# A change to a kernel

A Trainium2 kernel in Tile. Each change is traced through the code before it is run; then its result is given, and at the end why.

## The inputs

From the reference program:

~~~python
D_MODEL = 2048
BATCH = 1
SEQ = 512
DEPTH = 1
CHUNK = 64
D_SSM = D_MODEL
SSM_HEAD_DIM = 64
SSM_HEADS = D_SSM // SSM_HEAD_DIM
SSM_GROUPS = 8
HEADS_PER_GROUP = SSM_HEADS // SSM_GROUPS
D_STATE = 128
SSM_CONV = 4
D_XBC = D_SSM + 2 * SSM_GROUPS * D_STATE
NORM_GROUPS = 8
D_CONV = D_MODEL
CONV_GROUPS = 32
CONFORMER_KERNEL = 31
D_MIX = D_SSM + D_CONV
SPLITS = [D_SSM, D_SSM + D_XBC, D_SSM + D_XBC + SSM_HEADS,
          D_SSM + D_XBC + SSM_HEADS + D_CONV, D_SSM + D_XBC + SSM_HEADS + 2 * D_CONV]
D_IN = D_SSM + D_XBC + SSM_HEADS + 3 * D_CONV
EPS = 1e-5
kernel_name = "hybrid_ssd_conformer_conv_trunk"
_first_inputs = setup_inputs
_narrow_inputs = setup_inputs
~~~

The reference program's inputs, by name, type and shape:

~~~text
x: float32 [1, 512, 2048]
norm_w: float32 [1, 2048]
w_in: float32 [1, 2048, 12320]
ssm_conv_w: float32 [1, 4, 4096]
ssm_conv_b: float32 [1, 4096]
dt_bias: float32 [1, 32]
a_log: float32 [1, 32]
d_skip: float32 [1, 32]
ssm_norm_w: float32 [1, 2048]
conf_conv_w: float32 [1, 31, 2048]
conf_conv_b: float32 [1, 2048]
ln_w: float32 [1, 2048]
ln_b: float32 [1, 2048]
w_out: float32 [1, 4096, 2048]
final_norm_w: float32 [2048]
~~~

## The kernel

This version passes the check below. Parts that the changes do not touch are left out, as marked.

~~~python
# ... lines 1 to 7 stand in the diff
from concourse._compat import with_exitstack
F32 = mybir.dt.float32
F16 = mybir.dt.float16
BF16 = mybir.dt.bfloat16
I32 = mybir.dt.int32
AF = mybir.ActivationFunctionType
ALU = mybir.AluOpType
PSUM = bass.MemoryType.PSUM
DRAM = bass.MemoryType.DRAM
P = 128
S = 512
D = 2048
KT = D // P
TT = S // P
NH = 32
NG = 8
HG = NH // NG
GC = D // NG
KC = 31
EPS = 1e-5
PAIRS = (4, 2, 2, 2, 2, 2, 2, 0)
ITEM_NS, POST_NS, SLACK_NS = 10360.0, 1200.0, 1000.0
class Split:
    def __init__(self, hi, lo, inv):
        self.hi, self.lo, self.inv = hi, lo, inv
    def cols(self, a, b):
        return self.hi[:, a:b], self.lo[:, a:b]
class Vector:
    def __init__(self, nc):
        self.nc, self.ns = nc, 0.0
    def __getattr__(self, name):
        op = getattr(self.nc.vector, name)
        def call(out, *a, **k):
# ... lines 41 to 47 stand in the diff
    def __init__(self, ctx, tc, t, out):
        self.ctx, self.tc, self.nc, self.t, self.out = ctx, tc, tc.nc, t, out
        self.v = Vector(tc.nc)
        pool = self.pool
        self.const = pool("const", 1)
        self.raw = pool("raw", 3)
        self.wsp = pool("wsp", 3)
        self.big = pool("big", 1)
        self.mix = pool("mix", 1)
# ... lines 57 to 67 stand in the diff
        return self.tiny.tile([P, n], dtype, name=name)
    def th(self):
        return self.wk.tile([P, S], F32, name="th", bufs=3)
    def rsqrt(self, a, x, b):
        v = self.v
        v.tensor_single_scalar(b.bitcast(I32), x.bitcast(I32), 1, op=ALU.logical_shift_right)
        v.tensor_scalar(a.bitcast(I32), b.bitcast(I32), -1.0, float(0x5F3759DF), op0=ALU.mult, op1=ALU.add)
        for _ in range(3):
            v.scalar_tensor_tensor(b, a, -0.5, x, op0=ALU.mult, op1=ALU.mult)
# ... lines 77 to 103 stand in the diff
    def low(self, lo, x, sc, hi):
        self.v.scalar_tensor_tensor(lo, x, sc, hi, op0=ALU.mult, op1=ALU.subtract)
    def mm(self, out, pairs):
        n = len(pairs)
        for i, (l, r) in enumerate(pairs):
            for j, (a, b) in enumerate(((l[0], r[0]), (l[0], r[1]), (l[1], r[0]))):
                self.nc.tensor.matmul(out, a, b, start=(i == 0 and j == 0), stop=(i == n - 1 and j == 2))
    def ut(self, k, a=0, b=S):
        return self.u[0][:, k, a:b], self.u[1][:, k, a:b]
    def load(self, i):
        if i != self.n_loaded or i >= len(self.items):
            return
        self.n_loaded += 1
        it = self.items[i]
        it["raw"] = []
        for ap in it["w"]:
            w = self.raw.tile([P, 2048], F32, name="raw")[:, :ap.shape[1]]
            self.nc.sync.dma_start(w, ap)
            it["raw"].append(w)
    def squares(self, i):
# ... lines 124 to 142 stand in the diff
            for w, hi in zip(it["raw"], it["hi"]):
                self.nc.scalar.activation(hi, w, AF.Copy, scale=it["sc"])
    def lows(self, i):
        if i >= len(self.items):
            return
        it = self.items[i]
        it["parts"] = []
        for w, hi in zip(it["raw"], it["hi"]):
# ... lines 151 to 167 stand in the diff
                next(chain)
            except StopIteration:
                self.taps.remove(chain)
    def fill_to(self, ns):
        while self.taps and self.v.ns < ns:
            self.fill()
    def conv31(self, ct, gl, taps):
        v = self.v
        c = self.cc_tile(ct)
        self.nc.scalar.activation(c, gl, AF.Identity, scale=taps[:, KC - 1:KC], bias=self.conf_b[:, ct:ct + 1])
        yield
        for d in range(1, KC):
            v.scalar_tensor_tensor(c[:, d:], gl[:, :S - d], taps[:, KC - 1 - d:KC - d], c[:, d:],
                                   op0=ALU.mult, op1=ALU.add)
# ... lines 182 to 212 stand in the diff
                                pattern=[[1, P]], channel_multiplier=-1)
        self.mask = c.tile([P, P], F32, name="mask")
# ... lines 215 to 299 stand in the diff
        yield
    def head_tables(self, it):
        nc, c, v = self.nc, self.const, self.v
        sh = [P, TT, NH]
        bc = lambda row: row.unsqueeze(1).broadcast_to(sh)
        flat = lambda x: x.rearrange("p t h -> p (t h)")
# ... lines 306 to 333 stand in the diff
        v.tensor_copy(flat(self.cum), got[0][:, 0:P])
        v.tensor_copy(flat(tot), got[0][:, P:2 * P])
        self.dth, self.dcd, self.expa, self.dtot = T("dth"), T("dcd"), T("expa"), T("dtot")
        v.tensor_tensor(raw, tot, self.cum, op=ALU.subtract)
        nc.scalar.activation(raw, raw, AF.Exp)
# ... lines 339 to 348 stand in the diff
            v.tensor_scalar_mul(h, w, 0.5)
            self.half_ln.append(h)
        def turn():
            pt = self.ps.tile([P, S], F32, name="ps")
            for i in range(TT):
                nc.tensor.transpose(pt[:NH, i * P:(i + 1) * P], self.cum[:, i, :], self.ident)
# ... lines 355 to 368 stand in the diff
            for d in (1, 2, 3):
                v.scalar_tensor_tensor(acc[:, d:], ps[:, :S - d], taps[:, 3 - d:4 - d], acc[:, d:],
                                       op0=ALU.mult, op1=ALU.add)
                if d < 3:
                    self.fill(1)
            yield
            th = self.th()
            nc.scalar.activation(th, acc, AF.Tanh, scale=0.5)
            yield
            v.scalar_tensor_tensor(acc, th, 1.0, acc, op0=ALU.add, op1=ALU.mult)
            self.group[name] = acc
# ... lines 380 to 386 stand in the diff
            self.nc.scalar.activation(ths[j], it["ps"][j], AF.Tanh, scale=hz)
        yield
        yield
        for j in range(2):
            self.v.scalar_tensor_tensor(z[:, 2 * j:2 * j + 2, :].rearrange("p t c -> p (t c)"), ths[j], 1.0,
                                        it["ps"][j], op0=ALU.add, op1=ALU.mult)
# ... lines 393 to 407 stand in the diff
            return
            yield
        return take
    def ssd(self, g):
        nc, wk, v, gr = self.nc, self.wk, self.v, self.group
        x0, x1, bT, cT = gr["x0"], gr["x1"], gr["bT"], gr["cT"]
        hs = slice(g * HG, (g + 1) * HG)
        y = wk.tile([P, TT, GC], F32, name="y")
        ss = self.small("yss", TT)
        v4 = lambda ap: ap.rearrange("p (h c) -> p h c", h=HG)
        hb = lambda tab: tab.unsqueeze(2).broadcast_to([P, HG, GC // HG])
        cs = lambda c: slice(c * P, (c + 1) * P)
        st = {}
        def rows(c):
# ... lines 422 to 424 left out
        def first(c):
            pt = self.ps.tile([P, S], F32, name="ps")
# ... lines 427 to 436 left out
                v.scalar_tensor_tensor(m[:, h, :], st["rows"][:, h, :], self.cum[:, c, hh:hh + 1], self.mask,
                                       op0=ALU.subtract, op1=ALU.min)
# ... lines 439 to 453 left out
            st["py"] = py = self.ps.tile([P, S], F32, name="ps")
# ... lines 455 to 462 left out
        def after_second(c):
# ... lines 464 to 480 left out
            z, hz = gr["z"]
            v.scalar_tensor_tensor(yc, yc, hz, z[:, c, :], op0=ALU.mult, op1=ALU.mult)
            junk = wk.tile([P, GC], F32, name="yo").bitcast(BF16)
# ... lines 484 to 486 left out
        for c in range(TT):
# ... lines 488 to 490 left out
            def both(c=c):
                second(c)
                if c < TT - 1:
                    first(c + 1)
            yield both
        after_second(TT - 1)
        ms = self.small("yms", TT)
        v.tensor_scalar(ms, ss, 1.0 / GC, EPS, op0=ALU.mult, op1=ALU.add)
# ... lines 499 to 504 stand in the diff
                ps = self.ps.tile([P, S], F32, name="ps")
                for c in range(TT):
                    nc.tensor.transpose(ps[:, cs(c)], y[:, c, j * P:(j + 1) * P], self.ident)
                st["out"].append(ps)
        yield turn
        for j, ps in enumerate(st["out"]):
            kt = g * 2 + j
            m = self.mixed[kt // 4]
# ... lines 513 to 544 stand in the diff
            nc.scalar.activation(lv, c, AF.Identity, scale=self.ln_w[:, ct:ct + 1], bias=self.ln_b[:, ct:ct + 1])
            nc.scalar.activation(tv, c, AF.Tanh, scale=self.half_ln[0][:, ct:ct + 1],
                                 bias=self.half_ln[1][:, ct:ct + 1])
            v.scalar_tensor_tensor(tg, tg, 1.0, it["ps"], op0=ALU.add, op1=ALU.mult)
            yield
# ... lines 550 to 558 stand in the diff
        if p == 0:
            hi = wk.tile([P, 4 * S], F16, name="z")
            lo = wk.tile([P, 4 * S], F16, name="y")
# ... lines 562 to 573 stand in the diff
                self.start_output()
# ... lines 575 to 589 stand in the diff
        self.acc = [self.big.tile([P, 2, D], F32, name=f"big{i}") for i in range(2)]
        for i in range(TT):
            nc.sync.dma_start(self.row(i), self.t["x"][i * P:(i + 1) * P, :])
        self.oss = self.const.tile([P, TT, 4], F32, name="oss")
    def row(self, i):
        return self.acc[i // 2][:, i % 2, :]
    def take_out(self, d, p):
# ... lines 597 to 604 stand in the diff
            for i in range(TT):
                row = self.row(i)[:, ds]
                v.scalar_tensor_tensor(row, it["ps"][i], sc, row, op0=ALU.mult, op1=ALU.add)
                if p == 7:
                    junk = self.wk.tile([P, GC], F32, name="yo").bitcast(BF16)
                    nc.scalar.activation(junk, row, AF.Square, accum_out=self.oss[:, i, d:d + 1])
                if p == 7 and d == 3:
                    self.finish(i)
            if d > 0 and p == 0:
                for i in range(TT):
                    row = self.row(i)[:, (d - 1) * S:d * S]
                    v.tensor_tensor(row, row, self.fw[:, (d - 1) * S:d * S], op=ALU.mult)
            if d == 3 and p == 0:
                self.part = self.const.tile([P, TT], F32, name="part")
                v.tensor_tensor(self.part, self.oss[:, :, 0], self.oss[:, :, 1], op=ALU.add)
                v.tensor_tensor(self.part, self.part, self.oss[:, :, 2], op=ALU.add)
                v.tensor_scalar(self.part, self.part, 1.0 / D, EPS, op0=ALU.mult, op1=ALU.add)
            return
            yield
# ... lines 624 to 630 stand in the diff
        nc.scalar.activation(row[:, :2 * S], row[:, :2 * S], AF.Copy, scale=r)
        nc.scalar.dma_start(out[:, :2 * S], row[:, :2 * S])
        v.scalar_tensor_tensor(row[:, 3 * S:], row[:, 3 * S:], r, self.fw[:, 3 * S:], op0=ALU.mult, op1=ALU.mult)
        v.tensor_scalar_mul(row[:, 2 * S:3 * S], row[:, 2 * S:3 * S], r)
        nc.sync.dma_start(out[:, 2 * S:], row[:, 2 * S:])
# ... lines 636 to 679 stand in the diff
            next(take, None)
            self.high(i + 1)
            next(take, None)
# ... lines 683 to 710 stand in the diff
            pass
# ... lines 712 to 714 left out
def _layout(inp):
    a = {k: np.asarray(v) for k, v in inp.items()}
    c = np.ascontiguousarray
    w = a["w_in"][0].reshape(KT, P, -1)
    cols = lambda lo, n: w[:, :, lo:lo + n]
    def blocks(lo, n):
        b = cols(lo, n * P).reshape(KT, P, n, P)
        return b.transpose(2, 1, 0, 3).reshape(n, P, KT * P)
# ... lines 723 to 755 left out
~~~

## The check

Each version is built for the chip and then run in the instruction-level simulator with its race detector on. The run must end, and the outputs must be finite and agree with the reference within bounds. A version can fail by a data race, a semaphore race, a deadlock, NaN or inf, wrong values, a read of memory that it has not written, or a refusal by the build. The simulator fills memory that was never written with NaN and refuses most reads of bytes that still belong to an earlier tile. Tile gives a tile its slot at its first write; tiles of one tag take their slots in the order in which the code first writes them, while other ready work may be reordered; a deadlock over slots is found when the kernel is built.

## Change 1, to the kernel above

~~~diff
--- before.py
+++ after.py
@@ -1,7 +1,6 @@
 from contextlib import ExitStack
 import numpy as np
 import concourse.bass as bass
-import concourse.bass_isa as bass_isa
 import concourse.tile as tile
 from concourse import mybir
 from concourse.masks import make_identity
@@ -41,7 +40,7 @@
             n = 1
             for x in out.shape[1:]:
                 n *= x
-            self.ns += 110.0 + n * 1.05
+            self.ns += (110.0 if n > P else 200.0) + n * 1.05
             return op(out, *a, **k)
         return call
 class Kernel:
@@ -57,11 +56,12 @@
         self.ccp = pool("ccp", 4)
         self.wk = pool("wk", 1)
         self.tiny = pool("tiny", 4)
-        self.pp = pool("pp", 4, space=PSUM)
+        self.pp = pool("pp", 3, space=PSUM)
         self.ps = pool("ps", 3, space=PSUM)
         self.pst = pool("pst", 1, space=PSUM)
+        self.pk = pool("pk", 1, space=PSUM)
         self.dram = pool("dram", 1, space=DRAM)
-        self.posts, self.taps, self.turn, self.pe_later = [], [], 0, []
+        self.posts, self.taps, self.turn, self.pe_queue = [], [], 0, []
     def pool(self, name, bufs, **kw):
         return self.ctx.enter_context(self.tc.tile_pool(name=name, bufs=bufs, **kw))
     def small(self, name, n=1, dtype=F32):
@@ -77,27 +77,38 @@
             v.tensor_tensor(b, b, a, op=ALU.mult)
             v.scalar_tensor_tensor(a, b, 1.5, a, op0=ALU.add, op1=ALU.mult)
         return a
-    def rsqrt1(self, x):
+    def rsqrt_steps(self, x):
         v = self.v
         a, b, h = self.small("rs_a"), self.small("rs_b"), self.small("rs_h")
         v.tensor_single_scalar(b.bitcast(I32), x.bitcast(I32), 1, op=ALU.logical_shift_right)
         v.tensor_scalar_mul(h, x, -0.5)
+        yield
         v.tensor_scalar(a.bitcast(I32), b.bitcast(I32), -1.0, float(0x5F3759DF), op0=ALU.mult, op1=ALU.add)
         for _ in range(3):
+            yield
             v.tensor_scalar(b, a, a, h, op0=ALU.mult, op1=ALU.mult)
+            yield
             v.tensor_scalar(a, b, 1.5, a, op0=ALU.add, op1=ALU.mult)
+        yield
         return a
-    def peak(self, s):
-        m = self.small("sc_m")
-        self.nc.gpsimd.partition_all_reduce(m, s, P, bass_isa.ReduceOp.max)
-        self.nc.gpsimd.tensor_scalar_max(m, m, 2.0 ** -100)
-        return m
+    def rsqrt1(self, x):
+        steps = self.rsqrt_steps(x)
+        while True:
+            try:
+                next(steps)
+            except StopIteration as end:
+                return end.value
+    def total(self, sums):
+        ps = self.pk.tile([P, 1], F32, name="pk")
+        for i, x in enumerate(sums):
+            self.nc.tensor.matmul(ps, self.ones16, x.bitcast(BF16)[:, 1:2], start=(i == 0), stop=(i == len(sums) - 1))
+        return ps
     def scales(self, m, bound=0, keep=None):
         g = self.nc.gpsimd
         e = self.small("sc_e", 1, I32)
         self.v.tensor_scalar(e, m.bitcast(I32), 1, 0x7F800000, op0=ALU.logical_shift_right, op1=ALU.bitwise_and)
-        sc = self.small("sc_s", 1, I32)
-        g.tensor_scalar(sc, e, -1.0, float((205 - bound) << 23), op0=ALU.mult, op1=ALU.add)
+        sc = self.const.tile([P, 1], I32, name=keep + "_s") if keep else self.small("sc_s", 1, I32)
+        self.v.tensor_scalar(sc, e, -1.0, float((205 - bound) << 23), op0=ALU.mult, op1=ALU.add)
         inv = self.const.tile([P, 1], I32, name=keep) if keep else self.small("sc_i", 1, I32)
         g.tensor_scalar(inv, e, 1.0, float((49 + bound) << 23), op0=ALU.mult, op1=ALU.add)
         return sc.bitcast(F32), inv.bitcast(F32)
@@ -124,19 +135,21 @@
         if i >= len(self.items):
             return
         it = self.items[i]
-        it["hi"], total = [], None
+        it["hi"], it["sq"] = [], []
         for k, w in enumerate(it["raw"]):
             hi = self.wsp.tile([P, 2048], F16, name="w_h", bufs=4)[:, :w.shape[1]]
             s = self.small(f"sq{k}")
             self.nc.scalar.activation(hi.bitcast(BF16), w, AF.Square, accum_out=s)
-            if total is not None:
-                self.nc.gpsimd.tensor_tensor(s, s, total, op=ALU.add)
-            total = s
             it["hi"].append(hi)
-        it["peak"] = self.peak(total)
+            it["sq"].append(s)
+    def totals(self, i):
+        if i < len(self.items):
+            self.items[i]["total"] = self.total(self.items[i]["sq"])
     def scale(self, i):
         if i < len(self.items):
-            self.items[i]["sc"], self.items[i]["inv"] = self.scales(self.items[i]["peak"])
+            it = self.items[i]
+            it["sc"], it["inv"] = self.scales(it["total"])
+            it["undo"] = it["ready"](it)
     def high(self, i):
         if i < len(self.items):
             it = self.items[i]
@@ -151,17 +164,30 @@
             lo = self.wsp.tile([P, 2048], F16, name="w_l", bufs=3)[:, :w.shape[1]]
             self.low(lo, w, it["sc"], hi)
             it["parts"].append(Split(hi, lo, it["inv"]))
-    def inv_of(self, it, factor=None):
-        x = self.small("inv" if factor is None else f"inv{factor}")
-        if factor is None:
-            self.nc.gpsimd.tensor_tensor(x, it["inv"], self.u_inv, op=ALU.mult)
-        else:
+    def undo(self, *factors, name="inv"):
+        def ready(it):
+            got = []
+            for i, f in enumerate(factors):
+                x = self.small(f"{name}{i}")
+                self.nc.gpsimd.tensor_scalar(x, it["inv"], self.u_inv, f, op0=ALU.mult, op1=ALU.mult)
+                got.append(x)
+            return got
+        return ready
+    def undo_taps(self, taps, factor, name):
+        def ready(it):
+            x = self.small("inv_t")
             self.nc.gpsimd.tensor_scalar(x, it["inv"], self.u_inv, factor, op0=ALU.mult, op1=ALU.mult)
-        return x
+            w = taps()
+            t = self.wk.tile([P, w.shape[-1]], F32, name=name, bufs=4)
+            self.nc.gpsimd.tensor_scalar_mul(t, w, x)
+            return t
+        return ready
     def fill(self, n=1):
         for _ in range(n):
             if not self.taps:
                 return
+            if len(self.taps) == 1:
+                self.v.ns += 120.0
             chain = self.taps[self.turn % min(2, len(self.taps))]
             self.turn += 1
             try:
@@ -182,31 +208,22 @@
             if d < KC - 1:
                 yield
         self.n_conv += 1
-        first, last = self.n_conv == 1, self.n_conv == KT
-        self.pe_later.append(lambda: self.nc.tensor.matmul(self.lnps, self.ones, c, start=first, stop=last))
+        if self.n_conv == 1:
+            self.lnsum = self.wk.tile([P, S], F32, name="mu")
+            self.nc.gpsimd.tensor_copy(self.lnsum, c)
+        else:
+            self.nc.gpsimd.tensor_tensor(self.lnsum, self.lnsum, c, op=ALU.add)
     def cc_tile(self, ct):
         return self.cc[ct // 4][:, (ct % 4) * S:(ct % 4 + 1) * S]
     def constants(self):
         nc, t, c = self.nc, self.t, self.const
         self.ident = c.tile([P, P], F32, name="ident")
         make_identity(nc, self.ident)
-        def load(name, shape):
-            x = c.tile(shape, F32, name="c_" + name)
-            nc.gpsimd.dma_start(x, t[name])
-            return x
-        self.norm_w = load("norm_w", [P, KT])
-        self.snw = load("ssm_norm_w", [P, KT])
-        rows = c.tile([P, 3, NH], F32, name="rows")
-        nc.gpsimd.dma_start(rows, t["head_rows"].partition_broadcast(P))
-        self.dt_bias, self.a_log, self.d_skip = (rows[:, i, :] for i in range(3))
-        self.conf_w = load("conf_w", [P, KT, KC])
-        self.conf_b = load("conf_b", [P, KT])
-        self.conv4_w = load("conv4_w", [P, 32, 4])
-        self.conv4_b = load("conv4_b", [P, 32])
-        self.ln_w = load("ln_w", [P, KT])
-        self.ln_b = load("ln_b", [P, KT])
+        self.norm_w = self.constant("norm_w", [P, KT], nc.scalar)
         self.ones = c.tile([P, P], F32, name="ones")
         nc.gpsimd.memset(self.ones, 1.0)
+        self.ones16 = c.tile([P, P], BF16, name="ones16")
+        nc.vector.memset(self.ones16, 1.0)
         self.tri = self.wk.tile([P, GC], F32, name="xdt", bufs=2)[:, :P]
         nc.gpsimd.memset(self.tri, 1.0)
         nc.gpsimd.affine_select(out=self.tri, in_=self.tri, compare_op=ALU.is_ge, fill=0.0, base=0,
@@ -215,85 +232,157 @@
         nc.gpsimd.memset(self.mask, 0.0)
         nc.gpsimd.affine_select(out=self.mask, in_=self.mask, compare_op=ALU.is_ge, fill=-30000.0, base=0,
                                 pattern=[[1, P]], channel_multiplier=-1)
-    def norm_scales(self):
+    def constant(self, name, shape, eng):
+        x = self.const.tile(shape, F32, name="c_" + name)
+        eng.dma_start(x, self.t[name])
+        return x
+    def more_constants(self):
+        nc = self.nc
+        load = lambda name, shape: self.constant(name, shape, nc.gpsimd)
+        rows = self.const.tile([P, 3, NH], F32, name="rows")
+        nc.gpsimd.dma_start(rows, self.t["head_rows"].partition_broadcast(P))
+        self.dt_bias, self.a_log, self.d_skip = (rows[:, i, :] for i in range(3))
+        self.conf_w = load("conf_w", [P, KT, KC])
+        self.conf_b = load("conf_b", [P, KT])
+        self.conv4_w = load("conv4_w", [P, 32, 4])
+        self.conv4_b = load("conv4_b", [P, 32])
+        self.ln_w = load("ln_w", [P, KT])
+        self.ln_b = load("ln_b", [P, KT])
+        self.snw = load("ssm_norm_w", [P, KT])
+    def squares_of(self, w, name):
         c = self.const
-        j = c.tile([P, 2, KT], F32, name="sqj")
-        s = c.tile([P, 2], F32, name="sqs")
-        got = []
-        for i, (w, bound) in enumerate(((self.norm_w, 6), (self.snw, 4))):
-            self.nc.scalar.activation(j[:, i], w, AF.Square, accum_out=s[:, i:i + 1])
-            sc, inv = self.scales(self.peak(s[:, i:i + 1]), bound, f"inv_n{i}")
-            ws = c.tile([P, KT], F32, name=f"ws{i}")
-            self.v.tensor_scalar_mul(ws, w, sc)
-            got.append((ws, inv))
-        (self.norm_ws, self.u_inv), (self.snws, self.y_inv) = got
+        j, s = c.tile([P, KT], F32, name=name + "_j"), c.tile([P, 1], F32, name=name + "_q")
+        self.nc.scalar.activation(j, w, AF.Square, accum_out=s)
+        return s
+    def norm_scale(self, w, total, bound, name):
+        sc, inv = self.scales(total, bound, name)
+        ws = self.const.tile([P, KT], F32, name=name + "_w")
+        self.nc.gpsimd.tensor_scalar_mul(ws, w, sc)
+        return ws, inv
     def input_norm(self):
-        nc, v = self.nc, self.v
+        nc, v, H = self.nc, self.v, S // 2
         self.u = [self.big.tile([P, KT, S], F16, name=f"big{i}") for i in range(2)]
-        xs, rows, ss = [], [], self.const.tile([P, TT], F32, name="ss")
+        ss = self.const.tile([P, TT, 2], F32, name="ss")
         diag = self.wk.tile([P, TT, P], F32, name="m", bufs=2)
+        half = lambda q: slice(q * D // 2, (q + 1) * D // 2)
+        xs = []
+        self.load(0)
         for i in range(TT):
             x = self.ccp.tile([P, D], F32, name="cc")
-            for q, eng in enumerate((nc.sync, nc.scalar)):
-                eng.dma_start(x[:, q * 1024:(q + 1) * 1024], self.t["x"][i * P:(i + 1) * P, q * 1024:(q + 1) * 1024])
+            for q, eng in enumerate((nc.scalar, nc.sync)):
+                eng.dma_start(x[:, half(q)], self.t["x"][i * P:(i + 1) * P, half(q)])
             xs.append(x)
-            if i == 1:
-                self.load(0)
         self.load(1)
         self.load(2)
-        for i, x in enumerate(xs):
+        self.more_constants()
+        def squares(i, q):
             junk = self.mix.tile([P, D], F16, name="mixh0")
-            nc.scalar.activation(junk.bitcast(BF16), x, AF.Square, accum_out=ss[:, i:i + 1])
+            nc.scalar.activation(junk[:, half(q)].bitcast(BF16), xs[i][:, half(q)], AF.Square,
+                                 accum_out=ss[:, i, q:q + 1])
+        def rstd(i):
             ms = self.small("msq")
-            v.tensor_scalar(ms, ss[:, i:i + 1], 1.0 / D, EPS, op0=ALU.mult, op1=ALU.add)
-            v.tensor_scalar_mul(diag[:, i, :], self.ident, self.rsqrt1(ms))
-            rows.append((x, diag[:, i, :]))
-            if i == 0:
-                self.norm_scales()
-            if i == 1:
-                self.squares(0)
-            if i == 2:
-                self.scale(0)
-                self.high(0)
-                self.lows(0)
-        early = 7
-        banks = [(self.pp if k % 2 == 0 else self.ps).tile([P, S], F32, name="pp" if k % 2 == 0 else "ps")
-                 for k in range(early)]
-        def turn(ps, k, i):
-            x, dg = rows[i]
-            nc.tensor.matmul(ps[:, i * P:(i + 1) * P], x[:, k * P:(k + 1) * P], dg, start=True, stop=True)
-        for i in range(TT - 1):
-            for k in range(early):
-                turn(banks[k], k, i)
-        for k in range(KT):
-            if k < early:
-                ps = banks[k]
-                turn(ps, k, TT - 1)
-            else:
-                ps = (self.pp if k % 2 == 0 else self.ps).tile([P, S], F32, name="pp" if k % 2 == 0 else "ps")
-                for i in range(TT):
-                    turn(ps, k, i)
-            hi, lo = self.ut(k)
-            nc.scalar.activation(hi, ps, AF.Copy, scale=self.norm_ws[:, k:k + 1])
-            self.low(lo, ps, self.norm_ws[:, k:k + 1], hi)
-            if k == KT // 2:
+            v.tensor_tensor(ms, ss[:, i, 0:1], ss[:, i, 1:2], op=ALU.add)
+            yield
+            v.tensor_scalar(ms, ms, 1.0 / D, EPS, op0=ALU.mult, op1=ALU.add)
+            yield
+            r = yield from self.rsqrt_steps(ms)
+            v.tensor_scalar_mul(diag[:, i, :], self.ident, r)
+        pools = ((self.pp, "pp"), (self.ps, "ps"), (self.pp, "pp"), (self.ps, "ps"), (self.ps, "ps"),
+                 (self.pst, "pst"))
+        banks = [pool.tile([P, S], F32, name=name) for pool, name in pools]
+        room, steps = 2 * len(banks), 2 * KT
+        def place(n):
+            b, j = n % len(banks), n // len(banks) % 2
+            return banks[b][:, j * H:(j + 1) * H]
+        def turn(n, i):
+            h, k = divmod(n, KT)
+            nc.tensor.matmul(place(n)[:, i * P:(i + 1) * P], xs[2 * h + i][:, k * P:(k + 1) * P],
+                             diag[:, 2 * h + i, :], start=True, stop=True)
+        self.norm_squares = self.squares_of(self.norm_w, "nw")
+        total = self.total([self.norm_squares])
+        self.squares(0)
+        self.totals(0)
+        self.norm_ws, self.u_inv = self.norm_scale(self.norm_w, total, 6, "nw")
+        self.scale(0)
+        squares(0, 0)
+        squares(0, 1)
+        self.high(0)
+        squares(1, 0)
+        squares(1, 1)
+        for _ in rstd(0):
+            pass
+        for n in range(room):
+            turn(n, 0)
+        self.lows(0)
+        for _ in rstd(1):
+            pass
+        for n in range(room):
+            turn(n, 1)
+        squares(2, 0)
+        squares(2, 1)
+        it = self.items[0]
+        it["ps"] = self.pp.tile([P, S], F32, name="pp")
+        turned, chains = room, [rstd(2)]
+        for n in range(steps):
+            h, k = divmod(n, KT)
+            cols = slice(h * H, (h + 1) * H)
+            hi, lo = self.ut(k, h * H, (h + 1) * H)
+            nc.scalar.activation(hi, place(n), AF.Copy, scale=self.norm_ws[:, k:k + 1])
+            self.low(lo, place(n), self.norm_ws[:, k:k + 1], hi)
+            for _ in range(2):
+                chains = [c for c in chains if next(c, self) is not self]
+            if n in (1, 3):
+                squares(3, n // 2)
+            if n == 3:
+                chains.append(rstd(3))
+            self.project_tile(it, k, h * H, (h + 1) * H)
+            for _ in range(2):
+                if turned < min(n + room + 1, steps) and (turned < KT or n > 3 and not chains):
+                    turn(turned, 0)
+                    turn(turned, 1)
+                    turned += 1
+            if n == 12:
                 self.squares(1)
+            if n == 14:
+                self.totals(1)
+            if n == 22:
+                self.scale(1)
+                self.high(1)
+                self.lows(1)
+                self.load(3)
+            if n == 24:
+                self.squares(2)
+            if n == 30:
+                self.totals(2)
+    def flush(self):
+        for go in self.pe_queue:
+            go()
+        self.pe_queue = []
+    def project_tile(self, it, k, lo=0, hi=S):
+        l, r = it["parts"][0].cols(k * P, (k + 1) * P), self.ut(k, lo, hi)
+        for j, (a, b) in enumerate(((l[0], r[0]), (l[1], r[0]), (l[0], r[1]))):
+            self.nc.tensor.matmul(it["ps"][:, lo:hi], a, b, start=(k == 0 and j == 0), stop=(k == KT - 1 and j == 2))
     def project(self, it):
         it["ps"] = self.pp.tile([P, S], F32, name="pp")
-        w = it["parts"][0]
-        self.mm(it["ps"], [(w.cols(k * P, (k + 1) * P), self.ut(k)) for k in range(KT)])
+        for k in range(KT):
+            self.project_tile(it, k)
+            if k == 3:
+                self.flush()
     def project_dt(self, it):
         it["ps"] = self.pp.tile([P, S], F32, name="pp")
         w = it["parts"][0]
         for i in range(TT):
             self.mm(it["ps"][:, i * NH:(i + 1) * NH],
                     [(self.ut(k, i * P, (i + 1) * P), w.cols(k * NH, (k + 1) * NH)) for k in range(KT)])
+        self.flush()
     def project_z(self, it):
         it["ps"] = [self.pp.tile([P, S], F32, name="pp") for _ in range(2)]
         for i in range(TT):
             self.mm(it["ps"][i // 2][:, (i % 2) * GC:(i % 2 + 1) * GC],
                     [(self.ut(k, i * P, (i + 1) * P), it["parts"][k // 8].cols((k % 8) * GC, (k % 8 + 1) * GC))
                      for k in range(KT)])
+            if i == 0:
+                self.flush()
     def take_dt(self, it):
         self.posts.append(self.head_tables(it))
         return
@@ -306,28 +395,33 @@
         room = self.wk.tile([P, 8, TT, NH], F32, name="z")
         raw, ex, q, w2, acc, dt, adt = (room[:, i] for i in range(7))
         psv = it["ps"][:, :TT * NH].rearrange("p (t h) -> p t h", t=TT)
-        v.scalar_tensor_tensor(raw, psv, self.inv_of(it), bc(self.dt_bias), op0=ALU.mult, op1=ALU.add)
+        v.scalar_tensor_tensor(raw, psv, it["undo"][0], bc(self.dt_bias), op0=ALU.mult, op1=ALU.add)
         nc.scalar.activation(ex, raw, AF.Abs)
         nc.scalar.activation(ex, ex, AF.Exp, scale=-1.0)
-        ea = self.wk.tile([P, NH], F32, name="ea")
+        got, ssq = [], self.squares_of(self.snw, "snw")
+        ea = self.a_log
         nc.scalar.activation(ea, self.a_log, AF.Exp)
         v.tensor_scalar_add(q, ex, 2.0)
         v.reciprocal(q, q)
         v.tensor_tensor(q, q, ex, op=ALU.mult)
         v.tensor_tensor(w2, q, q, op=ALU.mult)
         v.tensor_scalar(acc, w2, 2.0 / 19, 2.0 / 17, op0=ALU.mult, op1=ALU.add)
-        for k in (15, 13, 11, 9, 7, 5, 3, 1):
-            v.tensor_tensor(acc, acc, w2, op=ALU.mult)
-            v.tensor_scalar_add(acc, acc, 2.0 / k)
+        for ks in ((15, 13), (11, 9), (7, 5), (3, 1)):
+            yield
+            for k in ks:
+                v.tensor_tensor(acc, acc, w2, op=ALU.mult)
+                self.fill(1)
+                v.tensor_scalar_add(acc, acc, 2.0 / k)
+                self.fill(1)
         v.tensor_tensor(acc, acc, q, op=ALU.mult)
         v.scalar_tensor_tensor(dt, raw, 0.0, acc, op0=ALU.max, op1=ALU.add)
         v.scalar_tensor_tensor(adt, dt, -1.0, bc(ea), op0=ALU.mult, op1=ALU.mult)
-        got = []
         def sums():
             pc = self.ps.tile([P, S], F32, name="ps")
             nc.tensor.matmul(pc[:, 0:P], self.tri, flat(adt), start=True, stop=True)
             nc.tensor.matmul(pc[:, P:2 * P], self.ones, flat(adt), start=True, stop=True)
             got.append(pc)
+            got.append(self.total([ssq]))
         yield sums
         T = lambda name: c.tile(sh, F32, name=name)
         self.cum, tot = T("cum"), room[:, 7]
@@ -339,10 +433,13 @@
         nc.scalar.activation(ex, self.cum, AF.Exp)
         nc.scalar.activation(self.dtot, tot, AF.Exp)
         v.tensor_scalar_mul(self.dth, dt, 0.5)
-        self.dh = c.tile([P, NH], F32, name="dh")
+        self.dh = self.d_skip
         v.tensor_scalar_mul(self.dh, self.d_skip, 0.5)
         v.scalar_tensor_tensor(self.dcd, dt, 0.25, raw, op0=ALU.mult, op1=ALU.mult)
         v.tensor_scalar_mul(self.expa, ex, 0.5)
+        self.snws, self.y_inv = self.norm_scale(self.snw, got[1], 4, "snw")
+        for m in self.mixed[:4]:
+            m.inv = self.y_inv
         self.half_ln = []
         for w in (self.ln_w, self.ln_b):
             h = c.tile([P, KT], F32, name=f"half_ln{len(self.half_ln)}")
@@ -355,14 +452,13 @@
             got.append(pt)
         yield turn
         ct = self.th()[:NH]
-        v.tensor_copy(ct, got[1][:NH])
+        v.tensor_copy(ct, got[2][:NH])
         self.cum_rows = self.dram.tile([NH, S], F32, name="cum_rows")
         nc.sync.dma_start(self.cum_rows, ct)
     def conv4(self, name, ct):
         def take(it):
             nc, v, ps = self.nc, self.v, it["ps"]
-            taps = self.small("taps4", 4)
-            nc.gpsimd.tensor_scalar_mul(taps, self.conv4_w[:, ct, :], self.inv_of(it))
+            taps = it["undo"]
             acc = self.wk.tile([P, S], F32, name=name, bufs=2 if name[0] == "x" else 1)
             nc.scalar.activation(acc, ps, AF.Identity, scale=taps[:, 3:4], bias=self.conv4_b[:, ct:ct + 1])
             self.fill(1)
@@ -380,7 +476,7 @@
         return take
     def take_z(self, it):
         z = self.wk.tile([P, TT, GC], F32, name="z")
-        hz = self.inv_of(it, 0.5)
+        hz = it["undo"][0]
         ths = []
         for j in range(2):
             ths.append(self.th())
@@ -393,15 +489,14 @@
         self.group["z"] = (z, hz)
     def take_ca(self, it):
         self.gate = self.th()
-        self.nc.scalar.activation(self.gate, it["ps"], AF.Tanh, scale=self.inv_of(it, 0.5))
+        self.nc.scalar.activation(self.gate, it["ps"], AF.Tanh, scale=it["undo"][0])
         return
         yield
     def take_cv(self, ct):
         def take(it):
             if ct % 4 == 0:
                 self.cc.append(self.ccp.tile([P, 4 * S], F32, name="cc"))
-            taps = self.wk.tile([P, KC], F32, name="taps31", bufs=4)
-            self.nc.gpsimd.tensor_scalar_mul(taps, self.conf_w[:, ct, :], self.inv_of(it, 0.5))
+            taps = it["undo"]
             gl = self.wk.tile([P, S], F32, name="glu", bufs=4)
             self.v.scalar_tensor_tensor(gl, self.gate, 1.0, it["ps"], op0=ALU.add, op1=ALU.mult)
             self.taps.append(self.conv31(ct, gl, taps))
@@ -499,6 +594,7 @@
         r = self.rsqrt(self.small("rs4a", TT), ms, self.small("rs4b", TT))
         for c in range(TT):
             nc.scalar.activation(y[:, c, :], y[:, c, :], AF.Copy, scale=r[:, c:c + 1])
+        yield
         st["out"] = []
         def turn():
             for j in range(2):
@@ -513,32 +609,37 @@
             sl = slice((kt % 4) * S, (kt % 4 + 1) * S)
             nc.scalar.activation(m.hi[:, sl], ps, AF.Copy, scale=self.snws[:, kt:kt + 1])
             self.low(m.lo[:, sl], ps, self.snws[:, kt:kt + 1], m.hi[:, sl])
+        self.n_mixed += 1
     def layernorm_stats(self):
         nc, v = self.nc, self.v
+        ps = self.pst.tile([P, S], F32, name="pst")
+        yield lambda: nc.tensor.matmul(ps, self.ones, self.lnsum, start=True, stop=True)
         mu = self.wk.tile([P, S], F32, name="mu")
-        nc.scalar.activation(mu, self.lnps, AF.Copy, scale=1.0 / D)
-        vps = self.pst.tile([P, S], F32, name="pst")
+        nc.scalar.activation(mu, ps, AF.Copy, scale=1.0 / D)
+        acc = self.wk.tile([P, S], F32, name="glu", bufs=4)
         for q in range(4):
-            sqs = []
             for ct in range(4 * q, 4 * q + 4):
                 c = self.cc_tile(ct)
-                v.tensor_tensor(c, c, mu, op=ALU.subtract)
-                sq = self.wk.tile([P, S], F32, name="glu", bufs=4)
+                (nc.gpsimd if ct % 2 else v).tensor_tensor(c, c, mu, op=ALU.subtract)
+                sq = acc if ct == 0 else self.wk.tile([P, S], F32, name="glu", bufs=4)
                 nc.scalar.activation(sq, c, AF.Square)
-                sqs.append(sq)
-            def sums(q=q, sqs=sqs):
-                for j, sq in enumerate(sqs):
-                    nc.tensor.matmul(vps, self.ones, sq, start=(q == 0 and j == 0), stop=(q == 3 and j == 3))
-            yield sums
+                if ct > 0:
+                    nc.gpsimd.tensor_tensor(acc, acc, sq, op=ALU.add)
+            if q < 3:
+                yield
+        vps = self.pst.tile([P, S], F32, name="pst")
+        yield lambda: nc.tensor.matmul(vps, self.ones, acc, start=True, stop=True)
         ms = self.th()
         v.tensor_scalar(ms, vps, 1.0 / D, EPS, op0=ALU.mult, op1=ALU.add)
         self.rstd = self.rsqrt(self.wk.tile([P, S], F32, name="mu"), ms, self.th())
+        for ct in range(KT):
+            c = self.cc_tile(ct)
+            (nc.gpsimd if ct else v).tensor_tensor(c, c, self.rstd, op=ALU.mult)
     def take_cg(self, ct):
         def take(it):
             nc, v, wk = self.nc, self.v, self.wk
             c = self.cc_tile(ct)
-            hg, qg = self.inv_of(it, 0.5), self.inv_of(it, 0.25)
-            v.tensor_tensor(c, c, self.rstd, op=ALU.mult)
+            hg, qg = it["undo"]
             tg, tv = self.th(), self.th()
             nc.scalar.activation(tg, it["ps"], AF.Tanh, scale=hg)
             lv = wk.tile([P, S], F32, name="glu", bufs=4)
@@ -550,9 +651,19 @@
             yield
             v.scalar_tensor_tensor(lv, tv, 1.0, lv, op0=ALU.add, op1=ALU.mult)
             v.scalar_tensor_tensor(c, lv, qg, tg, op0=ALU.mult, op1=ALU.mult)
-            if ct % 4 == 3:
-                self.done.append(ct // 4)
+            self.posts.append(self.conv_squares(ct))
         return take
+    def conv_squares(self, ct):
+        p, j = divmod(ct, 4)
+        if j == 0:
+            self.conv_sums[p] = self.const.tile([P, 4], F32, name=f"conv_sums{p}")
+        junk = self.wk.tile([P, S], F32, name="glu", bufs=4).bitcast(BF16)[:, :S]
+        self.nc.scalar.activation(junk, self.cc_tile(ct), AF.Square, accum_out=self.conv_sums[p][:, j:j + 1])
+        if j == 3:
+            got = []
+            yield lambda: got.append(self.total([self.conv_sums[p][:, i:i + 1] for i in range(4)]))
+            self.conv_scales[p] = self.scales(got[0], 0, f"conv_{p}")
+            self.done.append(p)
     def split_conv(self):
         p = self.done.pop(0)
         nc, wk = self.nc, self.wk
@@ -562,12 +673,18 @@
         else:
             both = self.ccp.tile([P, 4 * S], F32, name="cc").bitcast(F16)
             hi, lo = both[:, :4 * S], both[:, 4 * S:]
-        s = self.small("sqc")
-        nc.scalar.activation(hi.bitcast(BF16), self.cc[p], AF.Square, accum_out=s)
-        sc, inv = self.scales(self.peak(s), 0, f"inv_c{p}")
+        sc, inv = self.conv_scales[p]
         nc.scalar.activation(hi, self.cc[p], AF.Copy, scale=sc)
         self.low(lo, self.cc[p], sc, hi)
         self.mixed[4 + p] = Split(hi, lo, inv)
+        return
+        yield
+    def undo_out(self, p):
+        def ready(it):
+            x = self.small("inv0")
+            self.nc.gpsimd.tensor_tensor(x, it["inv"], self.mixed[p].inv, op=ALU.mult)
+            return x
+        return ready
     def project_out(self, d, p):
         def go(it):
             if d == 0 and p == 0:
@@ -575,15 +692,16 @@
             m, w = self.mixed[p], it["parts"][0]
             it["ps"] = []
             for i in range(TT):
-                if p % 2 == 0:
-                    ps = self.pp.tile([P, S], F32, name="pp")
-                elif i < 3:
-                    ps = self.ps.tile([P, S], F32, name="ps")
+                if i == 3:
+                    ps = self.pst.tile([P, S], F32, name="pst")
                 else:
-                    ps = self.pst.tile([P, S], F32, name="pst")
+                    pool, name = ((self.pp, "pp"), (self.ps, "ps"))[p % 2]
+                    ps = pool.tile([P, S], F32, name=name)
                 self.mm(ps, [(m.cols(k * S + i * P, k * S + (i + 1) * P), w.cols(k * S, (k + 1) * S))
                              for k in range(4)])
                 it["ps"].append(ps)
+                if i == 0:
+                    self.flush()
         return go
     def start_output(self):
         nc = self.nc
@@ -597,8 +715,7 @@
         def take(it):
             nc, v = self.nc, self.v
             ds = slice(d * S, (d + 1) * S)
-            sc = self.small("osc")
-            nc.gpsimd.tensor_tensor(sc, it["inv"], self.mixed[p].inv, op=ALU.mult)
+            sc = it["undo"]
             if d == 0 and p == 7:
                 self.fw = self.ccp.tile([P, D], F32, name="cc")
                 nc.gpsimd.dma_start(self.fw, self.t["final_norm_w"].partition_broadcast(P))
@@ -624,7 +741,7 @@
         return take
     def finish(self, i):
         nc, v, row = self.nc, self.v, self.row(i)
-        ms = self.small("f_v")
+        ms = self.small("msq")
         v.tensor_scalar(ms, self.oss[:, i, 3:4], 1.0 / D, self.part[:, i:i + 1], op0=ALU.mult, op1=ALU.add)
         r = self.rsqrt1(ms)
         out = self.out[i * P:(i + 1) * P, :]
@@ -636,44 +753,46 @@
     def plan(self):
         t = self.t
         items = []
-        def add(w, pe, take, units=1, start=None):
-            items.append({"w": w, "pe": pe, "take": take, "units": units, "start": start})
+        def add(w, pe, take, ready, units=1, start=None):
+            items.append({"w": w, "pe": pe, "take": take, "ready": ready, "units": units, "start": start})
         blk = lambda i: [t["w_blk"][i]]
+        four = lambda i: self.undo_taps(lambda: self.conv4_w[:, i, :], 1.0, "taps4")
         ct0 = 0
         for g, pairs in enumerate(PAIRS):
             ct0 += pairs
             for ct in range(ct0 - pairs, ct0):
-                add(blk(48 + ct), self.project, self.take_ca)
+                add(blk(48 + ct), self.project, self.take_ca, self.undo(0.5))
                 if ct == 0:
-                    add([t["w_dt"]], self.project_dt, self.take_dt, 0.5)
-                add(blk(32 + ct), self.project, self.take_cv(ct))
-            add(blk(2 * g), self.project, self.conv4("x0", 2 * g))
-            add(blk(2 * g + 1), self.project, self.conv4("x1", 2 * g + 1))
-            add(blk(16 + g), self.project, self.conv4("bT", 16 + g))
-            add(blk(24 + g), self.project, self.conv4("cT", 24 + g))
-            add([t["w_z"][g, 0], t["w_z"][g, 1]], self.project_z, self.take_z, 2, lambda g=g: self.ssd(g))
+                    add([t["w_dt"]], self.project_dt, self.take_dt, self.undo(1.0), 0.5)
+                add(blk(32 + ct), self.project, self.take_cv(ct),
+                    self.undo_taps(lambda ct=ct: self.conf_w[:, ct, :], 0.5, "taps31"))
+            for name, i in (("x0", 2 * g), ("x1", 2 * g + 1), ("bT", 16 + g), ("cT", 24 + g)):
+                add(blk(i), self.project, self.conv4(name, i), four(i))
+            add([t["w_z"][g, 0], t["w_z"][g, 1]], self.project_z, self.take_z, self.undo(0.5, name="hz"), 2,
+                lambda g=g: self.ssd(g))
         for ct in range(KT):
-            add(blk(64 + ct), self.project, self.take_cg(ct))
+            add(blk(64 + ct), self.project, self.take_cg(ct), self.undo(0.5, 0.25))
         for d in range(4):
             for p in range(8):
-                add([t["w_o"][d, p]], self.project_out(d, p), self.take_out(d, p))
+                add([t["w_o"][d, p]], self.project_out(d, p), self.take_out(d, p), self.undo_out(p))
         self.items, self.n_loaded = items, 0
     def run(self):
         self.plan()
         self.group, self.cc, self.done, self.mixed = {}, [], [], [None] * 8
-        self.constants()
+        self.conv_sums, self.conv_scales, self.n_mixed = [None] * 4, [None] * 4, 0
         E = mybir.EngineType
         with self.tc.manual_schedule(engines={E.PE, E.DVE, E.Activation}):
             self.body()
     def body(self):
+        self.constants()
         self.input_norm()
         for i in range(4):
             self.mixed[i] = Split(self.mix.tile([P, 4 * S], F16, name=f"mixh{i}"),
-                                  self.mix.tile([P, 4 * S], F16, name=f"mixl{i}"), self.y_inv)
-        self.lnps = self.pst.tile([P, S], F32, name="pst")
-        take, stats, self.n_conv = iter(()), False, 0
-        clock = 0.0
-        for i, it in enumerate(self.items):
+                                  self.mix.tile([P, 4 * S], F16, name=f"mixl{i}"), None)
+        take, stats, self.n_conv = self.items[0]["take"](self.items[0]), False, 0
+        self.v.ns = 0.0
+        clock, starts, self.n_groups, self.rstd = 0.0, [], 0, None
+        for i, it in list(enumerate(self.items))[1:]:
             self.v.ns = max(self.v.ns, clock)
             clock += ITEM_NS * it["units"]
             self.scale(i + 1)
@@ -683,28 +802,29 @@
             self.lows(i + 1)
             for _ in take:
                 pass
+            self.squares(i + 2)
             self.load(i + 3)
             if it["start"]:
-                self.posts.append(it["start"]())
-            later, self.pe_later = self.pe_later, []
+                starts.append(it["start"])
+            if starts and (len(starts) + self.n_groups < NG or self.rstd is not None):
+                self.n_groups += 1
+                self.posts.append(starts.pop(0)())
+            if self.done and self.n_mixed == NG:
+                self.posts.append(self.split_conv())
+            it["pe"](it)
+            self.totals(i + 2)
             for post in list(self.posts):
                 self.fill(1)
-                got = next(post, None)
-                if got is None:
+                got = next(post, self)
+                if got is self:
                     self.posts.remove(post)
-                else:
-                    later.append(got)
+                elif got is not None:
+                    self.pe_queue.append(got)
                     clock += POST_NS
-            self.squares(i + 2)
-            if self.done and len(self.cc) == 4 and not self.posts:
-                self.split_conv()
             self.fill_to(clock - SLACK_NS)
-            if self.n_conv == KT and not self.pe_later and not stats:
+            if self.n_conv == KT and not stats:
                 stats = True
                 self.posts.append(self.layernorm_stats())
-            it["pe"](it)
-            for go in later:
-                go()
             take = it["take"](it)
             it.pop("raw", None)
         for _ in take:
~~~

### Trace

1. Hunks in order.
- Header and `Vector`: the `bass_isa` import goes; the DVE time estimate changes.
- Pools: `pp` 4→3 and a new `pk` with 1 bank; `pe_later` becomes `pe_queue`.
- `rsqrt_steps` is a generator; `peak` becomes `total`, a bf16 matmul into `pk`; `scales` moves `sc` to DVE.
- `squares`, `totals`, `scale`, `undo`, `undo_taps`: factors are made at scale time (tags `inv0`, `inv1`, `hz0`, `inv_t`, `taps4`, `taps31`).
- `conv31`: the sum goes to gpsimd in `lnsum` (tag `mu`).
- `input_norm`: half-bank transposes interleaved with item 0's projection.
- `flush` is called inside each projection.
- `head_tables` gains yields and the ssm norm scale; `a_log` and `d_skip` are overwritten in place.
- `layernorm_stats` is rewritten; `rstd` is multiplied in there.
- `conv_squares` and `undo_out` are added and `split_conv` is changed; output banks become `pp`/`ps` plus `pst`; the body loop is reordered.

2. PSUM: 3 + 3 + 1 + 1 = 8 banks, exactly full. `input_norm` takes pp×2, ps×3, pst×1, then `it["ps"]` as the third pp, plus `pk`. Eight fit.

3. `total`: is `x.bitcast(BF16)[:, 1:2]` the right half? Little-endian, so element 1 is the upper half of the fp32, which is a truncated bf16 of a positive number, 2 bytes aligned. `ones16` is written by a DVE memset first. The result has the sum on every partition. GpSimd cannot touch PSUM (the Trainium skill, PSUM page); the only reader of `m` is `self.v.tensor_scalar(e, m.bitcast(I32), ...)`, on DVE. `g` reads only `e`, in SBUF. Legal.

4. Range. With total in [1,2), the exponent field is 127, the half is 63, and sc = 2^(205-63-127) = 2^15; |w| < 1.42 gives about 46,400 < 65,504. Total in [2,4): sc = 2^14, |w| < 2, 32,768. Truncation costs 2^-8 at most and does not reach the limit. Total 0: `e` = 0, sc = 2^78, inv = 2^-78, and zero data stays zero, so dropping the 2^-100 floor makes no NaN. The integer arithmetic runs on multiples of 2^23 with at most 8 significant bits, exact in the fp32 ALU. Using the whole sum costs up to 3.5 bits of scale, which the hi/lo split absorbs.

5. `pk` with one slot: can PE wait on itself? At start: norm total, then `totals(0)`, then `norm_scale` reads the first. The second matmul waits for a DVE read that needs nothing from a later PE instruction. `totals(1)` at n=14 follows `scale(0)`; `totals(2)` at n=30 follows `scale(1)` at n=22. In the loop, `scale(i+1)` reads before `it["pe"](it)` flushes a queued total; the post reads that one after `self.totals(i + 2)` is traced, again a DVE read of finished PE work. Conv totals come once in four items. No cycle.

6. Half banks. `place(n)`: bank n%6, half n//6%2, room 12. At n the limit is `turned < n + 13`, so the newest turn n+12 overwrites place(n), whose two readers are already traced. Trips: n=0..3 take turned to 16. From 16 diagonals 2 and 3 are needed. `rstd` yields 10 times and ends on the 11th next; rstd(2) ends at n=5, rstd(3), appended at n=3, ends at n=9. At n=9 turned goes to 18, by 13 it is 26, at 19 it is 32. n=16 needs turn 16, present.

7. `start=True` on a turn clears written bits of the whole bank, not data; no turn accumulates. For item 0, columns 0:256 finish at n=15 (k=15), and columns 256:512 start at n=16 with a new `first_mm`. The first group is closed by then, so the clearing harms nothing (PSUM page). PE writing one half while ACT reads the other is same-bank traffic, which Tile orders by bank.

8. Startup items: `squares(0)` after `load(0)`; `items[0]["take"]` starts before the loop, and the loop begins at i=1 with `scale(2)`, whose total exists. Loads 0,1,2 then `load(3)` at n=22, then `load(4)` at i=1; `n_loaded` matches. `squares(3)` finds raw 3. Does `w_h` with 4 slots hold items i, i+1 and i+2? With a two-part z anywhere that is 4. `w_l`: 3.

9. `head_tables`: dt is item 1, its take runs at iteration 2. Yields at 2,3,4,5, `sums` at 6, tables at 7, `turn` at 7, end at 8. `room` uses tag `z`, next wanted by `take_z` of item 13, after 8. `got` is [pc, total, pt]; `got[1]` and `got[2]` agree. `mixed[:4]` exists before and gets `inv` at 7, long before `undo_out`.

10. Factors made early: `inv0` lives from scale(i) to take(i), three items; 4 slots. `hz0` has its own tag, one per group. `taps31` is now written two iterations before its chain starts; slot k needs chain k-4 finished. Group 0 gives four chains; chain 4 comes after five more items, by when roughly two or more chains are through. It would take four live chains to hold back the `taps31` write of chain 4; not seen.

11. `lnsum` on tag `mu`: copied at the first chain end, read by the PE matmul, then `mu` is written by ACT after that release; `rstd` takes the slot after all subtracts. `acc` holds one `glu` slot, three rotate for `sq`, each freed by a gpsimd add. No circular wait.

12. Is `rstd` multiplied into `c` before `take_cg(0)`? The post takes six steps (matmul, three plain yields, second matmul, final). `take_cg(0)` runs in the iteration of cg1, before posts. So stats must be appended by the end of the group-6 z iteration. Chain 15 starts at x0 of group 6; 6 units are 62 us plus about 2.4 us of `POST_NS`, against roughly 30 us of lows, conv4 and ssd, leaving a little over 30 us for 19 us plus the rest of chain 14. This is tight, and no line asserts it; late stats would give wrong values. The ssd vector work is in left-out lines, so the total cannot be closed.

13. Conv tail: cg15 at a, squares and yield at a+1, scales at a+2, split at a+3; out(0,7) is a+8 with its scale at a+7. `mixed[7]` is set. Splits 0..2 come earlier, provided `n_mixed == NG`; ssd(7) takes about eight iterations after rstd, within 16 cg items. `both` for p=1 takes cc[0]'s slot after split 0; `fw` takes the last one at p=7.

14. Output banks: p even uses pp×3 + pst, p odd ps×3 + pst. pst is reused each item, and the previous take, traced before, reads it. A flush between i=0 and i=1 takes slots whose readers sit in this iteration's posts, independent of later PE work.

15. Weighing: no certain fault. The riskiest access is `c` in `take_cg` relative to the stats post, a matter of the DVE clock model (step 12); next is `pk` with one slot, closed by `scale(i + 1)` standing ahead of the projection. The forecast is that it passes, with wrong values as the main alternative.

Verdict before the run: it passes the check (chance of passing: 71 in 100).

### Result

The version passed the check.

## Why change 1 passed

A near version read memory that it had not written, or went out of bounds:

~~~text
RuntimeError: Attempt to read data for sbuf tensor m_117 (id: 15) accessed memory that's uninitialized
~~~

From that version to this one (the hunks that bear on the fault; 18 others are left out):

~~~diff
--- before.py
+++ after.py
@@ -329,6 +331,5 @@
             self.low(lo, place(n), self.norm_ws[:, k:k + 1], hi)
             for _ in range(2):
-                for c in chains:
-                    next(c, None)
+                chains = [c for c in chains if next(c, self) is not self]
             if n in (1, 3):
                 squares(3, n // 2)
@@ -337,5 +338,5 @@
             self.project_tile(it, k, h * H, (h + 1) * H)
             for _ in range(2):
-                if turned < min(n + room + 1, steps) and (turned < KT or n >= 8):
+                if turned < min(n + room + 1, steps) and (turned < KT or n > 3 and not chains):
                     turn(turned, 0)
                     turn(turned, 1)
~~~

The easiest place to break is the transpose of a token block before its scaled diagonal exists. In `input_norm`, `turn(n, 1)` with n ≥ 16 reads `diag[:, 3, :]`, which only the last line of `rstd(3)` writes. That chain is appended at n = 3 and advanced twice per trip from n = 4. It has 10 yields, so the write is traced on the 11th `next`, at n = 9.

The near version opened these turns with `turned < KT or n >= 8`. At n = 8 `turned` is 16, the limit is 21, and `rstd(3)` has made only 10 calls. Hence `turn(16, 1)` read a quarter of the tile that nothing had written. `diag` carries the name `m`, and `ssd`, which runs later, also writes a tile called `m`, so `m_117` is likely `diag`; the message gives no instruction.

This version drops a finished chain with `next(c, self) is not self` and requires `n > 3 and not chains`. The first such turn therefore comes at n = 9, after the write. Transposes still lead their readers: `turned` is 18 at n = 9 and 26 at n = 13, while `place(16)` is read at n = 16.

The deciding rule comes from the code and the message: a dependency that Tile itself derives for a read can only point at a write already traced.

On a chip. No chip run of this version is shown, and a pass in the simulator leaves that open.

The trace in hindsight. The forecast was right. Step 6 decided it: it counted ten yields, put the end of `rstd(3)` at n = 9 and tied turns from 16 on to it, though step 15 ranked other accesses as riskier. Step 4 has two false figures. "Truncation costs 2^-8 at most": bf16 stores 7 fraction bits, so truncation loses just under 2^-7 relative. "|w| < 1.42 gives about 46,400": 1.42 × 32,768 is about 46,531, still below 65,504. Step 12 rested on left-out `ssd` lines and an estimated DVE clock; the pass settles that the statistics came in time for these inputs. Step 10 guessed at the number of live chains; the pass shows no deadlock there. Its "five more items" is also short by one: four `conv4` items, the z item and the next `take_ca` item, six in all, stand between the last `take_cv` item of group 0 and the next one.

To carry over. When a producer is split into generator steps interleaved with its consumer, count the `next` calls up to the final write, and check that the consumer's guard tests the chain's end rather than a trip number.
